# Buffer counts in the expert phase: depth of the weight prefetch ring and of the one-hot tiles that build the token lists

A Trainium2 kernel in Tile, reviewed for correctness before it was run.

## The reference

~~~python
import jax, jax.numpy as jnp
from jax import lax
import numpy as np
D_MODEL = 1024
BATCH = 1
SEQ = 512
DEPTH = 1
ATTN_HEADS = 8
ATTN_HD = 64
ATTN_WIDTH = ATTN_HEADS * ATTN_HD
DILATED_PATTERNS = ((128, 1), (512, 4), (2048, 16))
ATTN_BLOCK = 128
DN_HEADS = 4
DN_KD = 128
DN_VD = 128
DN_QK_WIDTH = DN_HEADS * DN_KD
DN_V_WIDTH = DN_HEADS * DN_VD
DN_CONV_DIM = 2 * DN_QK_WIDTH + DN_V_WIDTH
CONV_K = 4
DN_CHUNK = 64
D_MIX = ATTN_WIDTH + DN_V_WIDTH
IN_SPLITS = (ATTN_WIDTH, 2 * ATTN_WIDTH, 3 * ATTN_WIDTH,
             3 * ATTN_WIDTH + DN_CONV_DIM,
             3 * ATTN_WIDTH + DN_CONV_DIM + DN_V_WIDTH,
             3 * ATTN_WIDTH + DN_CONV_DIM + DN_V_WIDTH + DN_HEADS)
IN_COLS = 3 * ATTN_WIDTH + DN_CONV_DIM + DN_V_WIDTH + 2 * DN_HEADS
N_EXPERTS = 32
TOP_K = 4
D_EXPERT = 1024
SWIGLU_LIMIT = 7.0
SWIGLU_ALPHA = 1.702
MOE_BLOCK = 128
NORM_EPS = 1e-6
kernel_name = 'hybrid_dilated_attn_gdn_moe_adaln'
def rms_norm(x, w):
    xf = x.astype(jnp.float32)
    y = xf * lax.rsqrt(jnp.mean(xf * xf, axis=-1, keepdims=True) + NORM_EPS)
    return (y * w.astype(jnp.float32)).astype(x.dtype)
def l2_norm(x):
    return x * lax.rsqrt(jnp.sum(x * x, axis=-1, keepdims=True) + NORM_EPS)
def modulate(x, w, shift, scale):
    return rms_norm(x, w) * (1 + scale[:, None, :]) + shift[:, None, :]
def dilated_branch(q, k, v, window, dilation):
    B, S, H, Dh = q.shape
    L = S // dilation
    span = window // dilation
    nb = -(-L // ATTN_BLOCK)
    Lp = nb * ATTN_BLOCK
    def to_sub(t):
        t = t.astype(jnp.float32).reshape(B, L, dilation, H, Dh).transpose(0, 2, 3, 1, 4)
        return jnp.pad(t, ((0, 0), (0, 0), (0, 0), (0, Lp - L), (0, 0)))
    def window_blocks(t):
        t = jnp.pad(t, ((0, 0), (0, 0), (0, 0), (ATTN_BLOCK, 0), (0, 0)))
        t = t.reshape(B, dilation, H, nb + 1, ATTN_BLOCK, Dh)
        return jnp.concatenate([t[:, :, :, :-1], t[:, :, :, 1:]], axis=-2)
    qb = to_sub(q).reshape(B, dilation, H, nb, ATTN_BLOCK, Dh)
    kw = window_blocks(to_sub(k))
    vw = window_blocks(to_sub(v))
    s = jnp.einsum('bdhnqe,bdhnke->bdhnqk', qb, kw) * (ATTN_HD ** -0.5)
    dist = (jnp.arange(ATTN_BLOCK)[:, None] + ATTN_BLOCK) - jnp.arange(2 * ATTN_BLOCK)[None, :]
    band = (dist >= 0) & (dist <= span)
    kpos = jnp.arange(nb)[:, None] * ATTN_BLOCK - ATTN_BLOCK + jnp.arange(2 * ATTN_BLOCK)[None, :]
    mask = band[None, :, :] & (kpos >= 0)[:, None, :]
    s = jnp.where(mask, s, -jnp.inf)
    m = jnp.max(s, axis=-1, keepdims=True)
    p = jnp.exp(s - m)
    den = jnp.sum(p, axis=-1)
    o = jnp.einsum('bdhnqk,bdhnke->bdhnqe', p, vw) / den[..., None]
    lse = m[..., 0] + jnp.log(den)
    o = o.reshape(B, dilation, H, Lp, Dh)[:, :, :, :L].transpose(0, 3, 1, 2, 4).reshape(B, S, H, Dh)
    lse = lse.reshape(B, dilation, H, Lp)[:, :, :, :L].transpose(0, 3, 1, 2).reshape(B, S, H)
    return o, lse
def dilated_attention(q, k, v):
    outs, lses = [], []
    for window, dilation in DILATED_PATTERNS:
        o, lse = dilated_branch(q, k, v, window, dilation)
        outs.append(o)
        lses.append(lse)
    wts = jax.nn.softmax(jnp.stack(lses, axis=0), axis=0)
    return jnp.einsum('gbsh,gbshe->bshe', wts, jnp.stack(outs, axis=0))
def causal_short_conv(x, w):
    S = x.shape[1]
    xp = jnp.pad(x, ((0, 0), (CONV_K - 1, 0), (0, 0)))
    y = w[CONV_K - 1] * x
    for j in range(CONV_K - 1):
        y = y + w[j] * xp[:, j:j + S]
    return y
def gated_delta_rule(q, k, v, g, beta):
    B, S, H, Dk = q.shape
    Dv = v.shape[-1]
    C = DN_CHUNK
    N = S // C
    q = l2_norm(q) * (Dk ** -0.5)
    k = l2_norm(k)
    def chunk(t):
        return jnp.swapaxes(t.reshape((B, N, C, H) + t.shape[3:]), 2, 3)
    qc, kc, vc, gc, bc = chunk(q), chunk(k), chunk(v), chunk(g), chunk(beta)
    gc = jnp.cumsum(gc, axis=-1)
    tril = jnp.tril(jnp.ones((C, C), dtype=bool))
    strict = jnp.tril(jnp.ones((C, C), dtype=bool), -1)
    decay = jnp.exp(jnp.where(tril, gc[..., :, None] - gc[..., None, :], -jnp.inf))
    kb = kc * bc[..., None]
    vb = vc * bc[..., None]
    a_low = jnp.where(strict, jnp.einsum('bnhie,bnhje->bnhij', kb, kc) * decay, 0.0)
    lhs = a_low + jnp.eye(C, dtype=jnp.float32)
    u = lax.linalg.triangular_solve(lhs, vb, left_side=True, lower=True)
    w = lax.linalg.triangular_solve(lhs, kb * jnp.exp(gc)[..., None], left_side=True, lower=True)
    intra = jnp.einsum('bnhie,bnhje->bnhij', qc, kc) * decay
    q_dec = qc * jnp.exp(gc)[..., None]
    k_dec = kc * jnp.exp(gc[..., -1:] - gc)[..., None]
    g_last = jnp.exp(gc[..., -1])
    def step(state, xs):
        qd, kd, u_i, w_i, intra_i, gl = xs
        v_new = u_i - jnp.einsum('bhce,bhef->bhcf', w_i, state)
        o = jnp.einsum('bhce,bhef->bhcf', qd, state) + jnp.einsum('bhij,bhjf->bhif', intra_i, v_new)
        state = state * gl[..., None, None] + jnp.einsum('bhce,bhcf->bhef', kd, v_new)
        return state, o
    xs = tuple(jnp.moveaxis(t, 1, 0) for t in (q_dec, k_dec, u, w, intra, g_last))
    state0 = jnp.zeros((B, H, Dk, Dv), jnp.float32)
    _, o = lax.scan(step, state0, xs)
    return o.transpose(1, 0, 3, 2, 4).reshape(B, S, H, Dv)
def hybrid_mixer(h, w_in, conv_w, A_log, dt_bias, dn_norm_w, w_out):
    B, S, _ = h.shape
    proj = h @ w_in
    aq, ak, av, dqkv, dz, db, da = jnp.split(proj, IN_SPLITS, axis=-1)
    shp_a = (B, S, ATTN_HEADS, ATTN_HD)
    attn_out = dilated_attention(aq.reshape(shp_a), ak.reshape(shp_a), av.reshape(shp_a))
    attn_out = attn_out.reshape(B, S, ATTN_WIDTH).astype(h.dtype)
    dqkv = jax.nn.silu(causal_short_conv(dqkv, conv_w)).astype(jnp.float32)
    dq, dk, dv = jnp.split(dqkv, (DN_QK_WIDTH, 2 * DN_QK_WIDTH), axis=-1)
    g = -jnp.exp(A_log.astype(jnp.float32)) * jax.nn.softplus(da.astype(jnp.float32) + dt_bias.astype(jnp.float32))
    beta = jax.nn.sigmoid(db.astype(jnp.float32))
    o = gated_delta_rule(dq.reshape(B, S, DN_HEADS, DN_KD), dk.reshape(B, S, DN_HEADS, DN_KD),
                         dv.reshape(B, S, DN_HEADS, DN_VD), g, beta)
    o = rms_norm(o, dn_norm_w) * jax.nn.silu(dz.astype(jnp.float32).reshape(B, S, DN_HEADS, DN_VD))
    dn_out = o.reshape(B, S, DN_V_WIDTH).astype(h.dtype)
    return jnp.concatenate([attn_out, dn_out], axis=-1) @ w_out
def clamped_swiglu(hgu):
    gate, up = jnp.split(hgu, 2, axis=-1)
    gate = jnp.minimum(gate, SWIGLU_LIMIT)
    up = jnp.clip(up, -SWIGLU_LIMIT, SWIGLU_LIMIT)
    return gate * jax.nn.sigmoid(SWIGLU_ALPHA * gate) * (up + 1)
def routed_moe(h, w_router, b_router, w1, b1, w2, b2):
    B, S, D = h.shape
    T = B * S
    xt = h.reshape(T, D)
    logits = (xt @ w_router + b_router).astype(jnp.float32)
    top_v, top_e = lax.top_k(logits, TOP_K)
    gates = jax.nn.softmax(top_v, axis=-1)
    A = T * TOP_K
    e_flat = top_e.reshape(A)
    tok_flat = jnp.repeat(jnp.arange(T, dtype=jnp.int32), TOP_K)
    g_flat = gates.reshape(A)
    order = jnp.argsort(e_flat)
    se, stok, sg = e_flat[order], tok_flat[order], g_flat[order]
    counts = jnp.zeros((N_EXPERTS,), jnp.int32).at[e_flat].add(1)
    padded = (counts + MOE_BLOCK - 1) // MOE_BLOCK * MOE_BLOCK
    pend = jnp.cumsum(padded)
    pstart = pend - padded
    cstart = jnp.cumsum(counts) - counts
    dest = pstart[se] + (jnp.arange(A, dtype=jnp.int32) - cstart[se])
    P = A + N_EXPERTS * MOE_BLOCK
    NB = P // MOE_BLOCK
    row_tok = jnp.zeros((P,), jnp.int32).at[dest].set(stok)
    row_gate = jnp.zeros((P,), jnp.float32).at[dest].set(sg)
    block_exp = jnp.minimum(jnp.searchsorted(pend, jnp.arange(NB) * MOE_BLOCK, side='right'),
                            N_EXPERTS - 1).astype(jnp.int32)
    xs = xt[row_tok].reshape(NB, MOE_BLOCK, D)
    def expert_block(args):
        xb, e = args
        return clamped_swiglu(xb @ w1[e] + b1[e]) @ w2[e] + b2[e]
    yb = lax.map(expert_block, (xs, block_exp)).reshape(P, D)
    y = jnp.zeros((T, D), h.dtype).at[row_tok].add(yb * row_gate[:, None].astype(yb.dtype))
    return y.reshape(B, S, D)
def setup_inputs(seed: int = 0) -> dict:
    key = jax.random.key(seed)
    ks = jax.random.split(key, 20)
    D, L, E, F = D_MODEL, DEPTH, N_EXPERTS, D_EXPERT
    nrm = jax.random.normal
    return {
        'x': nrm(ks[0], (BATCH, SEQ, D), jnp.float32),
        'c': nrm(ks[1], (BATCH, D), jnp.float32),
        'w_ada': nrm(ks[2], (L, D, 6 * D), jnp.float32) * (0.5 * D ** -0.5),
        'b_ada': nrm(ks[3], (L, 6 * D), jnp.float32) * 0.02,
        'norm1_w': 1.0 + 0.05 * nrm(ks[4], (L, D), jnp.float32),
        'w_in': nrm(ks[5], (L, D, IN_COLS), jnp.float32) * (D ** -0.5),
        'conv_w': nrm(ks[6], (L, CONV_K, DN_CONV_DIM), jnp.float32) * 0.5,
        'A_log': jnp.log(jax.random.uniform(ks[7], (L, DN_HEADS), jnp.float32, 1.0, 16.0)),
        'dt_bias': jax.random.uniform(ks[8], (L, DN_HEADS), jnp.float32, -4.5, -2.5),
        'dn_norm_w': 1.0 + 0.05 * nrm(ks[9], (L, DN_VD), jnp.float32),
        'w_out': nrm(ks[10], (L, D_MIX, D), jnp.float32) * (D_MIX ** -0.5),
        'norm2_w': 1.0 + 0.05 * nrm(ks[11], (L, D), jnp.float32),
        'w_router': nrm(ks[12], (L, D, E), jnp.float32) * (D ** -0.5),
        'b_router': nrm(ks[13], (L, E), jnp.float32) * 0.01,
        'w1': nrm(ks[14], (L, E, D, 2 * F), jnp.float32) * (D ** -0.5),
        'b1': nrm(ks[15], (L, E, 2 * F), jnp.float32) * 0.01,
        'w2': nrm(ks[16], (L, E, F, D), jnp.float32) * (F ** -0.5),
        'b2': nrm(ks[17], (L, E, D), jnp.float32) * 0.01,
        'final_norm_w': 1.0 + 0.05 * nrm(ks[18], (D,), jnp.float32),
    }
def reference(x, c, w_ada, b_ada, norm1_w, w_in, conv_w, A_log, dt_bias, dn_norm_w, w_out,
              norm2_w, w_router, b_router, w1, b1, w2, b2, final_norm_w):
    cond = jax.nn.silu(c)
    for l in range(DEPTH):
        mod = cond @ w_ada[l] + b_ada[l]
        shift1, scale1, gate1, shift2, scale2, gate2 = jnp.split(mod, 6, axis=-1)
        h = modulate(x, norm1_w[l], shift1, scale1)
        x = x + gate1[:, None, :] * hybrid_mixer(h, w_in[l], conv_w[l], A_log[l], dt_bias[l],
                                                 dn_norm_w[l], w_out[l])
        h = modulate(x, norm2_w[l], shift2, scale2)
        x = x + gate2[:, None, :] * routed_moe(h, w_router[l], b_router[l], w1[l], b1[l], w2[l], b2[l])
    return rms_norm(x, final_norm_w)
_drawn_inputs = setup_inputs
def setup_inputs(seed=0):
    import zlib
    import numpy as np
    out = dict(_drawn_inputs(seed))
    spreads = {}
    factors = {'norm1_w': 3.339,
     'dn_norm_w': 4.469,
     'b_router': 30.47,
     'b1': 64.0,
     'b2': 64.0,
     'norm2_w': 5.017}
    for name, (base, spread) in spreads.items():
        noise = np.random.default_rng([zlib.crc32(name.encode()), seed]).standard_normal(out[name].shape)
        drawn = base * np.exp(spread * noise) if base else spread * noise
        out[name] = __import__('jax').numpy.asarray(drawn.astype(out[name].dtype))
    for name, factor in factors.items():
        out[name] = (out[name] * factor).astype(out[name].dtype)
    return out
~~~

## The kernel before

This version passed the check below.

Parts that the change does not touch are left out, as marked.

~~~python
from contextlib import ExitStack, contextmanager
import math
import concourse.bass as bass
import concourse.tile as tile
from concourse import mybir
from concourse._compat import with_exitstack
F32 = mybir.dt.float32
F32R = mybir.dt.float32r
BF16 = mybir.dt.bfloat16
I32 = mybir.dt.int32
U32 = mybir.dt.uint32
AF = mybir.ActivationFunctionType
OP = mybir.AluOpType
AX = mybir.AxisListType
PSUM = bass.MemoryType.PSUM
DRAM = bass.MemoryType.DRAM
P = 128
T = 512
NTB = T // P
D = 1024
KT = D // P
NEG = -1.0e30
EPS = 1e-6
ALPHA = 1.702
GATE_MAX = 7.0 * ALPHA / (1.0 + math.exp(-7.0 * ALPHA))
Z0, DK0, DQ0, DV0 = 3072, 2048, 1536, 2560
ROOM = [128, 128, 64, 64, 96, 64, 64, 192, 32, 96, 32, 160, 64, 64, 128, 64, 128, 64, 96, 64, 96, 64, 96, 32, 96, 64, 96, 64,
        32, 96, 64, 64]
SLOTS = sorted(range(2, 32), key=lambda i: -ROOM[i]) + [0, 1]
ROUNDS = [[(2, o) for o in range(0, r - 63, 64)] + ([(4, r - 32)] if r % 64 else []) for r in ROOM]
COLS, RG = [], []
# ... lines 32 to 35 left out
def tile_block(ctx: ExitStack, tc, x, c, w_ada, b_ada, norm1_w, w_in, conv_w, A_log, dt_bias, dn_norm_w,
               w_out, norm2_w, w_router, b_router, w1, b1, w2, b2, final_norm_w, tab, out):
    nc = tc.nc
    V, S, G, PE = nc.vector, nc.scalar, nc.gpsimd, nc.tensor
# ... lines 40 to 42 left out
    const = ctx.enter_context(tc.tile_pool(name="const", bufs=1))
    dram = ctx.enter_context(tc.tile_pool(name="dram", bufs=1, space=DRAM))
    psx = ctx.enter_context(ExitStack())
    psm = psx.enter_context(tc.tile_pool(name="psm", bufs=1, space=PSUM))
    wp = ctx.enter_context(tc.tile_pool(name="wp", bufs=1, reuse_waits="tile"))
    wx = ctx.enter_context(ExitStack())
    ws = wx.enter_context(tc.tile_pool(name="ws", bufs=1, reuse_waits="tile"))
    mp = wx.enter_context(tc.tile_pool(name="mp", bufs=1))
    hx = ctx.enter_context(ExitStack())
    hp = hx.enter_context(tc.tile_pool(name="hp", bufs=1))
    ex = ctx.enter_context(ExitStack())
    ep = ex.enter_context(tc.tile_pool(name="ep", bufs=1, side="right"))
    def rawtile():
        return wp.tile([P, 2080], F32, name="raw", bufs=2)
    def bank(name, n=4):
        return psm.tile([P, n, 512 // n], F32, name=name, tag="x", bufs=6)
    flat = lambda t: t.rearrange("p a b -> p (a b)")
    def behind(i, name):
        tc.add_manual_dep(i, name, mybir.DependencyInfo(mybir.DependencyClass.NoSync, mybir.DependencyReason.DATA),
# ... lines 62 to 75 left out
    ident = const.tile([P, P], F32, name="ident")
    nc.sync.dma_start(ident, tab[:, 0:P])
    rows = ep.tile([120, P], F32, name="rows")
# ... lines 79 to 83 left out
    xn = ep.tile([P, NTB, D], F32, name="xn")
    for b in range(NTB):
        nc.sync.dma_start(xn[:, b], x[b * P:(b + 1) * P, :])
    ones = const.tile([P, P], F32, name="ones")
    V.memset(ones, 1.0)
    epsc = const.tile([P, 1], F32, name="epsc")
    V.memset(epsc, EPS)
    mhalf = const.tile([P, 16], F32, name="mhalf")
    V.memset(mhalf, -0.5)
    cols = const.tile([P, 120], F32, name="cols")
    cond = const.tile([P, KT], F32, name="cond")
# ... lines 95 to 99 left out
    hH = hp.tile([P, KT, T], F32R, name="hH")
    hL = hp.tile([P, KT, T], F32R, name="hL")
    xT = ep.tile([P, KT, T], F32, name="xT")
    st = const.tile([P, 16], F32, name="st")
# ... lines 104 to 115 left out
    def split(t, n, eng=V, pool=ws):
        wh = pool.tile([P, 2080], F32R, name="wH", bufs=2 if pool is ws else 1)[:, :n]
        wl = pool.tile([P, 2080], F32R, name="wL", bufs=2 if pool is ws else 1)[:, :n]
# ... lines 119 to 129 left out
    mod1 = const.tile([P, 16], F32, name="mod1")
    a1 = const.tile([P, KT], F32, name="a1")
    pz = [bank("z_ps", 1) for b in range(NTB)]
    first = [psm.tile([P, 512], F32, name="mm", bufs=2) for j in range(2)]
    def modulation(k0, n):
        w, m = n * P, 16 // n
        acc = ep.tile([P, 2, w], F32, name="acc", tag="acc2", bufs=2)
        for kk in range(0, KT, m // 2):
            r = ep.tile([P, 2048], F32, name="raw0", bufs=3).rearrange("p (k s n) -> p k s n", s=2, n=w)
# ... lines 139 to 191 left out
    wh, wl = (ws.tile([P, 2080], F32R, name=n, bufs=2)[:, :2048] for n in ("wH", "wL"))
# ... lines 193 to 209 left out
    tabc = const.tile([P, 165], F32, name="tabc")
# ... lines 211 to 213 left out
    tabb = ep.tile([P, 3, P], F32, name="tabb", tag="acc2", bufs=2)
    nc.sync.dma_start(tabb, tab[:, 1152:1536].rearrange("p (i n) -> p i n", i=3))
    beforeb = const.tile([P, P], BF16, name="beforeb")
    iotaS = const.tile([P, P], BF16, name="iotaS")
    onesb = const.tile([P, P], BF16, name="onesb")
    sel = const.tile([P, 32], BF16, name="sel")
# ... lines 220 to 222 left out
    ab = const.tile([P, 8], F32, name="ab")
    S.dma_start(ab[:, 0:4], A_log.to_broadcast([P, 4]))
    S.dma_start(ab[:, 4:8], dt_bias.to_broadcast([P, 4]))
    wr = const.tile([P, KT, 32], F32, name="wr")
    nc.sync.dma_start(wr, w_router[0].rearrange("(k p) e -> p k e", p=P))
    br = const.tile([P, 32], F32, name="br")
# ... lines 229 to 231 left out
    dn = dx_.enter_context(tc.tile_pool(name="dn", bufs=1, side="right", reuse_waits="tile"))
    tabm = dn.tile([P, 1024], F32, name="tabm")
    G.dma_start(tabm, tab[:, 128:1152])
    negm = dn.tile([P, P], BF16, name="negm")
    identb = dn.tile([P, P], BF16, name="identb")
    negf = dn.tile([P, P], F32, name="dnw")
# ... lines 238 to 243 left out
    def tw(name):
        return dn.tile([P, 4, P], F32, name=name, tag="tw", bufs=11)
    def by_channel(wu, j):
        wh, wl = wu
        ps = psm.tile([P, 512], F32, name="mm", bufs=2)
# ... lines 249 to 254 left out
    def by_token(wu, b, w):
        wh, wl = wu
        ps = psm.tile([P, 512], F32, name="mm", bufs=2)
# ... lines 258 to 263 left out
    zs = dn.tile([P, NTB, 512], F32, name="zs")
    ba = const.tile([P, NTB, 8], F32, name="ba")
# ... lines 266 to 277 left out
    vtok = dn.tile([P, NTB, 4, P], F32, name="vtok")
    ktok = dn.tile([P, NTB, 4, P], F32, name="ktok")
    qT = dn.tile([P, 4, T], F32, name="qT")
    kT = mp.tile([P, 4, T], F32, name="kT", tag="kX")
    sn = const.tile([P, 3, 8, NTB], F32, name="sn")
# ... lines 283 to 361 left out
    dnw = dn.tile([P, P], F32, name="dnw")
    nc.sync.dma_start(dnw, dn_norm_w.to_broadcast([P, P]))
    sm = const.tile([P, 6, 16], F32, name="sm")
    beta, gg, beg = sm[:, 0], sm[:, 1], sm[:, 2]
    sp = const.tile([P, 4, 16], F32, name="sp")
# ... lines 367 to 389 left out
    BT = mp.tile([P, 16, P], F32, name="BT")
    IT = dn.tile([P, 16, P], F32, name="IT")
# ... lines 392 to 410 left out
    NB, BS, HC = 4, 32, 16
    da = dram.tile([16, NB, BS, BS], F32, name="da")
    db = dram.tile([16, P], F32, name="db")
    dx = dram.tile([16, NB, BS, BS], F32, name="dx")
    pb = bank("pb")
    PE.transpose(pb[:16, 0], beta, ident)
    X = mp.tile([P, 16, P], F32, name="X", tag="kX")
# ... lines 418 to 421 left out
    blk = dn.tile([P, 2, BS, HC], F32, name="blk", tag="av1")
# ... lines 423 to 444 left out
    for u in range(2):
        for base, dst in ((0, aq), (512, ak)):
            wu = take(2)
            for j in range(2):
                ps = by_channel(wu, j)
                t = dn.tile([P, T], F32, name="aqk", bufs=2) if u == j == 1 else mp.tile([P, T], F32, name="aqk", tag="h", bufs=8)
# ... lines 451 to 456 left out
        av.append(dn.tile([P, NTB, 256], F32, name=f"av{u}"))
# ... lines 458 to 472 left out
    bcp = wx.enter_context(tc.tile_pool(name="bcp", bufs=1, reuse_waits="tile"))
    bc = bcp.tile([P, 3 * D], F32, name="bc")
    gate2 = const.tile([P, D], F32, name="gate2")
# ... lines 476 to 499 left out
    ap = apx.enter_context(tc.tile_pool(name="ap", bufs=1, reuse_waits="tile"))
    st_ = [dn.tile([P, 4, P], F32, name=f"st{i}") for i in range(2)]
    on = vtok
    kd = ap.tile([P, NTB - 1, 4, P], F32, name="kd")
# ... lines 504 to 506 left out
    def delta():
# ... lines 508 to 513 left out
        def finish(ch, o4, r):
            cs = slice(ch * P, (ch + 1) * P)
            V.tensor_tensor(o4, o4, r, op=OP.mult)
            if ch == 0:
                mD.extend(mp.tile([P, 4, T], F32R, name=n, tag=t) for n, t in (("mHd", "BT"), ("mLd", "kX")))
# ... lines 519 to 604 left out
                V.tensor_tensor(oq, pq, bc_(sm[:, 3], ch), op=OP.mult)
                V.tensor_tensor(on[:, ch], oq, po, op=OP.add)
            else:
                S.copy(on[:, ch], po)
            yield
            o4 = on[:, ch]
            t = tw("osq")
            for h in range(4):
                S.activation(t[:, h], o4[:, h], AF.Square, accum_out=so[:, 0, ch * 4 + h:ch * 4 + h + 1])
            V.tensor_scalar(so[:, 1, ns], so[:, 0, ns], 1.0 / P, EPS, op0=OP.mult, op1=OP.add)
            G.tensor_tensor(so[:, 2, ns], so[:, 1, ns], mhalf[:, :4], op=OP.pow)
            G.tensor_tensor(flat(o4), flat(o4), zs[:, ch, :512], op=OP.mult)
            yield
            late_.append((ch, o4, so[:, 2, ns, None].to_broadcast([P, 4, P])))
            if ch:
                finish(*late_.pop(0))
        finish(*late_.pop(0))
        for h in range(4):
            mH[4 + h], mL[4 + h] = mD[0][:, h], mD[1][:, h]
    def item(p, b, po):
        u, j = p // 2, p % 2
        n = P * (b + 1)
        prs = []
        for hh in range(2):
            rs = slice(64 * hh, 64 * hh + 64)
            ps = flat(bank("ps"))
            PE.matmul(ps[:, :n], aq[p][rs, b * P:b * P + P], ak[p][rs, :n], start=True, stop=True)
            pr = ap.tile([P, T], F32, name="pr", bufs=4)
            sc = ap.tile([P, 4], F32, name="sc", bufs=6)
            V.tensor_tensor_reduce(out=pr[:, :n], in0=nab[:, T - n:], in1=ps[:, :n], scale=1.0,
                                   scalar=3.0e38, op0=OP.add, op1=OP.min, accum_out=sc[:, 0:1])
            S.activation(pr[:, :n], pr[:, :n], AF.Exp, bias=sc[:, 0:1], scale=-1.0, accum_out=sc[:, 1:2])
            prs.append((pr, sc))
        yield
        for hh, (pr, sc) in enumerate(prs):
            V.reciprocal(sc[:, 2:3], sc[:, 1:2])
            if hh:
                S.mul(pr[:, :n], pr[:, :n], sc[:, 2:3])
            else:
                V.tensor_scalar(pr[:, :n], pr[:, :n], sc[:, 2:3], None, op0=OP.mult)
        yield
        pts = []
        for hh in range(2):
            pt = bank("pt")
            for i in range(b + 1):
                PE.transpose(pt[:, i], prs[hh][0][:, i * P:i * P + P], ident)
            pT = ap.tile([P, 4, P], F32, name="pT", bufs=4)
            S.copy(pT[:, :b + 1], pt[:, :b + 1])
            pts.append(pT)
        yield
        for i in range(b + 1):
            for hh in range(2):
                PE.matmul(po[64 * hh:64 * hh + 64, b], av[u][:, i, j * P + 64 * hh:j * P + 64 * hh + 64], pts[hh][:, i],
                          start=(i == 0), stop=(i == b))
        if b == NTB - 1:
            mH[p] = mp.tile([P, T], F32R, name="mH", tag="h", bufs=8)
            mL[p] = mp.tile([P, T], F32R, name="mL", tag="h", bufs=8)
            S.copy(mH[p], flat(po))
            V.tensor_tensor(mL[p], flat(po), mH[p].bitcast(F32), op=OP.subtract)
    def attention():
        live = []
        for s in range(19):
            if s < 16:
                if s % 4 == 0:
                    po = bank("po")
                live.append(item(s // 4, s % 4, po))
            for g in reversed(live):
                next(g, None)
            live = live[-3:]
            yield
    def router():
        psb = bank("psb", 1)
        a2c = const.tile([P, KT], F32, name="a2c")
        for half in range(2):
            pt = bank("pt")
            for i in range(4):
                PE.transpose(pt[:, i], shift2[:, (half * 4 + i) * P:(half * 4 + i + 1) * P], ident)
            rT = tw("rT")
            S.copy(rT, pt)
            yield
            for i in range(4):
                k = half * 4 + i
                PE.matmul(psb[:, 0, :32], rT[:, i], wr[:, k], start=(k == 0), stop=(k == KT - 1))
            pt = bank("pt")
            for i in range(4):
                PE.transpose(pt[:, i], a2[:, (half * 4 + i) * P:(half * 4 + i + 1) * P], ident)
            V.tensor_copy(a2c[:, half * 4:half * 4 + 4], pt[:, :, 0])
            yield
        V.tensor_tensor(br, psb[:, 0, :32], br, op=OP.add)
        V.tensor_tensor(wr, wr, a2c[:, :, None].to_broadcast([P, KT, 32]), op=OP.mult)
    def merge(*gens):
        n = max(c for _, c in gens)
        got = [0.0] * len(gens)
        for s in range(n):
            for i, (g, c) in enumerate(gens):
                got[i] += c / n
                while got[i] >= 1.0 - 1e-9:
                    got[i] -= 1.0
                    next(g, None)
        for g, _ in gens:
            for _ in g:
                pass
    merge((delta(), 34), (attention(), 21), (router(), 2))
    apx.close()
    dx_.close()
    late = ctx.enter_context(tc.tile_pool(name="late", bufs=1, side="right", reuse_waits="tile"))
    op_ = wx.enter_context(tc.tile_pool(name="op", bufs=1, reuse_waits="tile"))
    E, HB, NR = 32, 64, 6
    NL, NM = 6, 6
    seq = [0]
    def rawx():
        s = seq[0] % (2 + NL + NM)
        seq[0] += 1
        if NL <= s < NL + 2:
            return rawtile()[:, :2048]
        pool, n = (late, NL) if s < NL else (moe, NM)
        return pool.tile([P, 2048], F32, name="raw", bufs=n)
    W = {}
    def load(which, e, src, upto=8, after=None):
        ts = W.setdefault((which, e), [])
        for i in range(len(ts), min(upto, 8 if which == 1 else 4)):
            t = rawx()
            if after is not None:
                G.tensor_copy(t[0:1, 0:1], after)
            if which == 1:
                nc.sync.dma_start(t, src[i * P:(i + 1) * P, :])
            else:
                nc.sync.dma_start(t.rearrange("p (k n) -> p k n", k=2),
                                  src[2 * i * P:2 * (i + 1) * P, :].rearrange("(k p) n -> p k n", p=P))
            ts.append(t)
    x1 = [op_.tile([P, D], F32, name=f"x1_{b}") for b in range(NTB)]
    for b in range(NTB):
        nc.sync.dma_start(x1[b], x[b * P:(b + 1) * P, :])
    h2d = dram.tile([T, D], F32, name="h2d")
    yd = dram.tile([T, D], F32, name="yd")
    lg = late.tile([P, NTB, E], F32, name="lg")
    s2 = late.tile([P, NTB, 8], F32, name="s2")
    mx8 = late.tile([P, NTB, 8], F32, name="mx8")
    ix8 = late.tile([P, NTB, 8], U32, name="ix8")
    ge = late.tile([P, NTB, 4], F32, name="ge")
    ixf = late.tile([P, NTB, 4], F32, name="ixf")
    o4 = late.tile([P, 2, NTB, 4, E], F32, name="o4", tag="o4")
    oh4, og4 = o4[:, 0], o4[:, 1]
    mkb = late.tile([P, 2, NTB, E], BF16, name="mkb")
    gt = late.tile([P, 2, NTB, E], F32, name="gt")
    by_e = lambda t: t.rearrange("p k e -> p e k")
    b1s = late.tile([P, 2048], BF16, name="b1s")
    b2s = late.tile([P, 1024], F32R, name="b2s")
    for i in range(4):
        f, ns = (oh4, og4)[i % 2].rearrange("p b k e -> p (b k e)"), slice(i * 512, i * 512 + 512)
        for p in range(3):
            nc.sync.dma_start(f[p * 32:p * 32 + 32], b1[0][:, ns])
        if i > 1:
            G.tensor_scalar(f[:96], f[:96], 1.0, None, op0=OP.add)
        S.copy(b1s[:96, ns], f[:96])
        V.tensor_tensor(f[:96], f[:96], b1s[:96, ns], op=OP.subtract)
        q = op_.tile([P, 512], BF16, name="junk")
        S.copy(q[:96], f[:96])
        S.copy(b1s[32:64, ns], q[32:64])
        V.tensor_tensor(b1s[64:96, ns], f[64:96], q[64:96], op=OP.subtract)
    for i in range(2):
        f, ns = flat(op_.tile([P, 4, P], F32, name="hT", bufs=2)), slice(i * 512, i * 512 + 512)
        for p in range(3):
            nc.sync.dma_start(f[p * 32:p * 32 + 32], b2[0][:, ns])
        G.tensor_tensor(f[:96], f[:96], gate2[:96, ns], op=OP.mult)
        S.mul(b2s[:96, ns], f[:96], ALPHA)
        V.scalar_tensor_tensor(b2s[32:64, ns], f[32:64], ALPHA, b2s[32:64, ns].bitcast(F32), op0=OP.mult, op1=OP.subtract)
    plg = psm.tile([P, NTB, E], F32, name="plg", tag="x", bufs=6)
    def proj(u, b):
        bs = slice(b * P, b * P + P)
        cs = slice(u * 256, u * 256 + 256)
        wh, wl = wo[u]
        ps = psm.tile([P, 512], F32, name="mm", bufs=2)[:, :256]
        for k in range(8):
            PE.matmul(ps, mH[k][:, bs], wh[:, k], start=(k == 0), stop=False)
            PE.matmul(ps, mH[k][:, bs], wl[:, k], start=False, stop=False)
            PE.matmul(ps, mL[k][:, bs], wh[:, k], start=False, stop=(k == 7))
        t = op_.tile([P, 256], F32, name="gm", bufs=2)
        V.tensor_tensor(t, ps, gate1[:, cs], op=OP.mult)
        V.tensor_tensor(x1[b][:, cs], x1[b][:, cs], t, op=OP.add)
    def route_half(b, half, between=lambda: None):
        xh = x1[b][:, half * 512:half * 512 + 512]
        S.activation(op_.tile([P, 512], BF16, name="junk"), xh, AF.Square, accum_out=s2[:, b, half:half + 1])
        pt = bank("pt")
        for i in range(4):
            PE.transpose(pt[:, i], xh[:, i * P:(i + 1) * P], ident)
        hT = op_.tile([P, 4, P], F32, name="hT", bufs=2)
        (S.copy if half else V.tensor_copy)(hT, pt)
        between()
        for i in range(4):
            PE.matmul(plg[:, b], hT[:, i], wr[:, half * 4 + i], start=(b == 0 and half == 0 and i == 0),
                      stop=(b == NTB - 1 and half == 1 and i == 3), skip_group_check=True)
    def gates_of(b):
        V.tensor_scalar(ge[:, b], mx8[:, b, 0:4], mx8[:, b, 0:1], None, op0=OP.subtract)
        S.activation(ge[:, b], ge[:, b], AF.Exp, accum_out=s2[:, b, 2:3])
        V.reciprocal(s2[:, b, 3:4], s2[:, b, 2:3])
        V.tensor_scalar(ge[:, b], ge[:, b], s2[:, b, 3:4], 1.0 / ALPHA, op0=OP.mult, op1=OP.mult)
        V.tensor_tensor(og4[:, b], oh4[:, b], ge[:, b, :, None].to_broadcast([P, 4, E]), op=OP.mult)
        V.tensor_reduce(out=gt[:, 0, b], in_=by_e(og4[:, b]), axis=AX.X, op=OP.add)
    XA, stored = {}, []
    def scaled(b, c0, c1):
        if c0 == 0:
            XA[b] = op_.tile([P, D], F32, name="xa", bufs=4)
        G.tensor_tensor(XA[b][:, c0:c1], x1[b][:, c0:c1], a2[:, c0:c1], op=OP.mult)
    def top4(b, between=lambda: None):
        route_half(b, 1, between)
        V.tensor_tensor(s2[:, b, 4:5], s2[:, b, 0:1], s2[:, b, 1:2], op=OP.add)
        V.tensor_scalar(s2[:, b, 5:6], s2[:, b, 4:5], 1.0 / D, EPS, op0=OP.mult, op1=OP.add)
        G.tensor_tensor(s2[:, b, 6:7], s2[:, b, 5:6], mhalf[:, :1], op=OP.pow)
        scaled(b, 768, D)
        if b == NTB - 1:
            store(b)
        V.scalar_tensor_tensor(lg[:, b], plg[:, b], s2[:, b, 6:7], br, op0=OP.mult, op1=OP.add)
        V.max(out=mx8[:, b], in_=lg[:, b])
        V.max_index(out=ix8[:, b], in_max=mx8[:, b], in_values=lg[:, b])
        V.tensor_copy(ixf[:, b], ix8[:, b, 0:4])
        V.tensor_tensor(oh4[:, b], iotaE[:, None, :].to_broadcast([P, 4, E]),
# ... lines 822 to 824 left out
    def store(b):
        x1b, xa = x1[b], XA[b]
        V.scalar_tensor_tensor(xa, xa, s2[:, b, 6:7], shift2, op0=OP.mult, op1=OP.add)
        Q = nc.sync if b >= 2 else S
# ... lines 829 to 836 left out
    pos0 = late.tile([P, NTB, 2], F32, name="pos0")
# ... lines 838 to 840 left out
    OH = {}
    def first_place(b):
# ... lines 843 to 846 left out
        OH[b] = op_.tile([P, P], F32, name="oh0", bufs=4)
        V.tensor_scalar(OH[b], iotaS, pos0[:, b, 0:1], None, op0=OP.is_equal)
    def first_rows(b):
        if b == 0:
            xacc.extend(psm.tile([P, 512], F32, name="mm", bufs=2).rearrange("p (k s) -> p k s", k=4) for _ in range(2))
        for k in range(KT):
            PE.matmul(xacc[k // 4][:, k % 4], XA[b][:, k * P:(k + 1) * P], OH[b], start=(b == 0 and k % 4 == 0),
                      stop=(b == NTB - 1 and k % 4 == 3), skip_group_check=True)
    prefetch(NL)
    for b in range(NTB):
        proj(0, b)
    wo_split(wo_raw[0])
    for b in range(NTB):
        proj(1, b)
        route_half(b, 0)
    wo_split(wo_raw[1])
    proj(2, 0)
    scaled(0, 0, 768)
    proj(2, 1)
    scaled(1, 0, 768)
    prefetch(NL + 2)
    proj(3, 0)
    top4(0)
    store(0)
    gates_of(0)
    proj(3, 1)
    top4(1)
    store(1)
    gates_of(1)
    rec0 = late.tile([P, NTB, 2, 6], BF16, name="rec0")
    def init_rec(r):
        n = r.shape[2]
        G.tensor_copy(r[:, :, :, 0], pcol[:, 0:1, None].to_broadcast([P, NTB, n]))
        for b in range(NTB):
            G.memset(r[:, b, :, 1], float(b - NTB))
        G.memset(r[:, :, :, 2], 1.0)
    init_rec(rec0)
    proj(2, 2)
    scaled(2, 0, 768)
    proj(3, 2)
    proj(2, 3)
    with in_order(V, G):
        top4(2)
        scaled(3, 0, 768)
        proj(3, 3)
        for b in range(3):
            first_place(b)
        store(2)
        top4(3, lambda: first_rows(0))
        first_rows(1)
        first_rows(2)
        first_place(3)
        first_rows(3)
    wx.close()
    moe = ctx.enter_context(tc.tile_pool(name="moe", bufs=1, reuse_waits="tile"))
    tabs = moe.tile([P, 64], F32, name="tabs")
    nc.sync.dma_start(tabs, tab[:, 1701:1765])
    slots, room = tabs[:, 0:E], tabs[:, E:2 * E]
    prefetch(NL + 4)
    with tc.issue_after(stored[-1]):
        prefetch(NL + 6)
    x0 = moe.tile([P, KT, P], F32, name="x0")
    with in_order(S, V):
        for half, pt in enumerate(xacc):
            (xlast := S.copy(x0[:, half * 4:half * 4 + 4], pt))
    XT = {c: (x0, 1, o) for c, (_, o) in zip(COLS[0], ROUNDS[0])}
    psx.close()
    ps2 = ctx.enter_context(tc.tile_pool(name="ps2", bufs=1, space=PSUM, reuse_waits="tile"))
    AL = []
    def accumulator():
        AL.append(ps2.tile([P, 512], F32, name="acc", bufs=6))
        return AL[-1]
    def accumulators(rounds, bsel):
        accs = []
        for g, _ in rounds:
            ac = [accumulator() for _ in range(2 if g == 2 else 1)]
            w, r = D // g, P // g
            for j, a in enumerate(ac):
                for n in range(g):
                    b = b1s[:96].rearrange("p (a c) -> p a c", a=2)[:, j:j + 3 - len(ac), n * w:n * w + w]
                    PE.matmul(a[n * r:n * r + r].rearrange("p (a c) -> p a c", c=w), bsel(r), b, start=True, stop=False,
                              skip_group_check=True)
            accs.append(ac)
        return accs
    def sel_of(i):
        t = sel if i < 2 else selp
        return lambda r: t[:96, i:i + 1].to_broadcast([96, r])
    ACC = [accumulators(ROUNDS[0], sel_of(0))]
    idx = late.tile([P, len(RG)], U32, name="idx")
    gate = late.tile([P, len(RG)], F32, name="gate")
    part = {2: hmask[:, 1:2], 4: selF[:, 32:33]}
    gate2s, iotas = {}, {}
    for g, w in ((2, 512), (4, 256)):
        r = P // g
        gate2s[g] = moe.tile([P, w], F32, name=f"gate2_{g}")
        iotas[g] = moe.tile([P, g, r], BF16, name=f"iota{g}")
        G.tensor_copy(iotas[g], iotaS[:, None, 0:r].to_broadcast([P, g, r]))
        for n in range(g):
            S.copy(gate2s[g][n * r:n * r + r], gate2[n * r:n * r + r, n * w:n * w + w])
    def positions(i):
        pp = ps2.tile([P, NTB, E], F32, name="tr", bufs=2)
        for b in range(NTB):
            for a in range(b + 1):
                PE.matmul(pp[:, b], beforeb if a == b else onesb, mkb[:, i, a], start=(a == 0), stop=(a == b))
        return pp
    def gate_parts(r, g):
        for i in range(3):
            V.tensor_copy(r[..., 3 + i], g)
            if i < 2:
                V.tensor_tensor(g, g, r[..., 3 + i], op=OP.subtract)
    def fill_lists(rounds, pos_of, rec_of, ix, go, gates=None):
        n = len(rounds)
        ohs, sl = {}, moe.tile([P, n, 6], F32, name="sl", tag="sl", bufs=2)
        for c0, c1 in ((0, 3), (3, 6)) if gates else ((0, 6),):
            if c0:
                gates()
            pl = ps2.tile([P, n, 6], F32, name="tr", bufs=2)
            for i, (g, o) in enumerate(rounds):
                if c0 == 0:
                    oh = ohs[i] = moe.tile([P, NTB, P], BF16, name="oh", bufs=4)
                    for b in range(NTB):
                        if o:
                            V.tensor_scalar(oh[:, b], flat3(iotas[g]), pos_of(i, b), float(-o), op0=OP.subtract, op1=OP.is_equal)
                        else:
                            V.tensor_scalar(oh[:, b], flat3(iotas[g]), pos_of(i, b), None, op0=OP.is_equal)
                for b in range(NTB):
                    PE.matmul(pl[:, i, c0:c1], ohs[i][:, b], rec_of(i, b)[:, c0:c1], start=(b == 0), stop=(b == NTB - 1))
            V.tensor_copy(sl[:, :, c0:c1], pl[:, :, c0:c1])
            if c0 == 0:
                f = moe.tile([P, 2, n], F32, name="slf", tag="slf", bufs=2)
                V.scalar_tensor_tensor(f[:, 0], sl[:, :, 1], 128.0, sl[:, :, 0], op0=OP.mult, op1=OP.add)
                V.tensor_scalar(f[:, 1], sl[:, :, 2], pcol[:, 1:2], pcol[:, 2:3], op0=OP.mult, op1=OP.add)
                V.tensor_tensor(f[:, 0], f[:, 0], f[:, 1], op=OP.add)
                for i, (g, _) in enumerate(rounds):
                    V.tensor_scalar(ix[:, i:i + 1], f[:, 0, i:i + 1], float(g), part[g], op0=OP.mult, op1=OP.add)
        V.tensor_reduce(out=go, in_=sl[:, :, 3:6], axis=AX.X, op=OP.add)
    flat3 = lambda t: t.rearrange("p a b -> p (a b)")
    g0 = late.tile([P, NTB, 2], F32, name="g0")
    def first_gates():
        gates_of(NTB - 2)
        gates_of(NTB - 1)
        V.tensor_copy(g0, gt[:, 0, :, 0:2])
        gate_parts(rec0, g0)
    n01 = len(ROUNDS[0] + ROUNDS[1])
    of01 = [0] * len(ROUNDS[0]) + [1] * len(ROUNDS[1])
    with in_order(V):
        fill_lists(RG[:n01], lambda i, b: pos0[:, b, of01[i]:of01[i] + 1], lambda i, b: rec0[:, b, of01[i]], idx[:, :n01],
                   gate[:, :n01], first_gates)
    rec = moe.tile([P, NTB, E, 6], BF16, name="rec")
    oe_ = moe.tile([P, 8 * E], F32, name="order").rearrange("p (i e) -> p i e", e=E)
    ev = moe.tile([P, 2, NR, E], F32, name="ev")
    NX = 4
    xg = [moe.tile([P, 512], F32, name=f"xg{i}") for i in range(NX)]
    for t in xg:
        z = S.mul(t.rearrange("p (a b) -> p a b", a=4), ident[:, None, :].to_broadcast([P, 4, P]), 0.0)
        behind(z.ins, xlast.ins.name)
    def transposed(src, name, g):
        m = 8 // g
        xs = moe.tile([P, 4, P], F32, name=name + "S", bufs=4 if name == "x" else 3)
        pt = ps2.tile([P, 4, P], F32, name="tr", bufs=2)
        for j in range(m):
            tc.keep_in_program_order(PE.transpose(pt[:, j], src[:, j * P:(j + 1) * P], ident))
        S.copy(xs[:, :m], pt[:, :m])
        return xs, g, 0
    XG, UT, AT = {}, {}, {}
    def gather(key, g, ix, t):
        t = t[:, :D // g]
        G.indirect_dma_start(out=t, out_offset=None, in_=h2d.rearrange("t (h d) -> (t h) d", h=g),
                             in_offset=bass.IndirectOffsetOnAxis(ap=ix, axis=0), bounds_check=g * T - 1, oob_is_err=False)
        XG[key] = t
    def of_channels(x, k, r):
        xs, g, o = x
        m = 8 // g
        return xs[:, k, o:o + r] if g == 1 else xs[:, k % m, k // m * r:k // m * r + r]
    def up(keys, rounds, tiles, bsel):
        xs = [XT.pop(c) for c in keys]
        accs = ACC.pop() if ACC else accumulators(rounds, bsel)
        for k, t in enumerate(tiles):
            order = list(zip(rounds, xs, accs))
            for (g, _), x, ac in order[::-1] if k % 2 else order:
                w, r = D // g, P // g
                for j, a in enumerate(ac):
                    for n in range(g):
                        m = t.rearrange("p (a c) -> p a c", a=2)[:, j:j + 3 - len(ac), n * w:n * w + w]
                        PE.matmul(a[n * r:n * r + r].rearrange("p (a c) -> p a c", c=w), of_channels(x, k, r), m, start=False,
                                  stop=(k == KT - 1), skip_group_check=True)
        for key, (g, _), ac in zip(keys, rounds, accs):
            w = D // g
            gl, li = (ac[0], ac[1]) if g == 2 else (ac[0][:, :w], ac[0][:, w:])
            sg = moe.tile([P, 512], F32, name="sg", bufs=2)[:, :w]
            ut = moe.tile([P, 512], F32, name="ut", bufs=3)[:, :w]
            S.activation(sg, gl, AF.Silu, scale=ALPHA)
            V.tensor_scalar(ut, li, -6.0, 8.0, op0=OP.max, op1=OP.min)
            V.scalar_tensor_tensor(ut, sg, GATE_MAX, ut, op0=OP.min, op1=OP.mult)
            UT[key] = ut
    def down(keys, rounds, tiles, ix, go, between=lambda i: None, last=False, first=False):
        as_ = [AT.pop(c) for c in keys]
        accs = [accumulator() for _ in rounds]
        for i, t in enumerate(tiles):
            order = list(zip(rounds, as_, accs))
            for (g, _), x, ac in order[::-1] if i % 2 else order:
                w, r = D // g, P // g
                for j in range(2):
                    k = 2 * i + j
                    for n in range(g):
                        PE.matmul(ac[n * r:n * r + r, :w], of_channels(x, k, r), t[:, j * D + n * w:j * D + n * w + w],
                                  start=(k == 0), stop=(k == KT - 1), skip_group_check=True)
            if i < 3:
                between(i)
        for q, ((g, _), py) in enumerate(zip(rounds, accs)):
            if last:
                add_rows(py, go[:, q:q + 1], ix[:, q:q + 1], first)
                continue
            w = D // g
            y = moe.tile([P, 512], F32, name="y", tag="y", bufs=3)[:, :w]
            V.scalar_tensor_tensor(y, py[:, :w], go[:, q:q + 1], gate2s[g], op0=OP.mult, op1=OP.mult)
            G.indirect_dma_start(out=yd.rearrange("t (h d) -> (t h) d", h=g),
                                 out_offset=bass.IndirectOffsetOnAxis(ap=ix[:, q:q + 1], axis=0), in_=y, in_offset=None,
                                 bounds_check=g * T - 1, oob_is_err=False, compute_op=OP.add)
    RES = {}
    def residual():
        for name, pool in (("res", moe), ("out", late)):
            ts = [pool.tile([P, 2048], F32, name="raw", bufs=NM if pool is moe else NL) for _ in range(2)]
            RES[name] = [ts[b // 2][:, b % 2 * D:b % 2 * D + D] for b in range(NTB)]
        for b in range(NTB):
            nc.sync.dma_start(RES["res"][b], yd[b * P:(b + 1) * P, :])
        RES["p2"] = [accumulator() for _ in range(2)]
        for n in range(2):
            bias2(RES["p2"][n], 1, n)
    def gates_by_expert():
        g4 = late.tile([P, 2048], F32, name="raw", bufs=NL)[:, :NTB * 3 * E].rearrange("p (b a e) -> p b a e", b=NTB, a=3)
        for b in range(NTB):
            G.tensor_copy(g4[:, b], gt[:, 0, b, None, :].to_broadcast([P, 3, E]))
        gT = moe.tile([P, 2048], F32R, name="raw", bufs=NM)[:96, :T]
        pt = flat(ps2.tile([P, 4, P], F32, name="tr", bufs=2))[:96]
# ... lines 1082 to 1088 left out
    def add_rows(py, gcol, ix, first):
        ixb = moe.tile([P, 1 + NTB], F32, name="ixb")
        V.tensor_copy(ixb[:, NTB:], ix)
        V.tensor_scalar(ixb[:, NTB:], ixb[:, NTB:], part[2], 0.5, op0=OP.subtract, op1=OP.mult)
        one = moe.tile([P, NTB, P], F32R, name="one")
# ... lines 1094 to 1096 left out
        y = moe.tile([P, D], F32, name="ylast", tag="big")
        yh, yl = (moe.tile([P, 512], F32R, name=n, tag="y", bufs=3) for n in ("yh", "yl"))
# ... lines 1099 to 1106 left out
        acc = [[flat(ps2.tile([P, 4, P], F32, name="tr", bufs=2)) for _ in range(2)], RES["p2"][:2], others[:2], others[2:]]
        fx = moe.tile([P, 3, 2 * NTB], F32, name="fx")
# ... lines 1109 to 1147 left out
    pc = ps2.tile([P, E], F32, name="tr", bufs=2)
# ... lines 1149 to 1151 left out
    cmp = moe.tile([P, E, E], F32, name="cmp", tag="big")
# ... lines 1153 to 1159 left out
    pe = late.tile([P, 1], F32, name="pe")
    V.scalar_tensor_tensor(t, esel, 1.0, r, op0=OP.mult, op1=OP.mult, accum_out=pe)
    selq = late.tile([P, E], F32, name="selq")
    selp = late.tile([P, E], BF16, name="selp")
    V.tensor_scalar(selq, iotaE, pe, None, op0=OP.is_equal)
    V.tensor_copy(selp, selq)
    pi = ps2.tile([P, E], F32, name="tr", bufs=2)
    PE.matmul(pi, pcol[0:E, 0:1].to_broadcast([E, P]), selq[0:E], start=True, stop=True)
    ei = late.tile([P, E], I32, name="ei")
# ... lines 1169 to 1184 left out
    posm = late.tile([P, NTB, E], F32, name="posm")
    place(posm, mkb[:, 1], positions(1))
    gate_parts(rec, gt[:, 1])
    fnw = late.tile([P, D], F32, name="fnw", tag="o4")
# ... lines 1189 to 1213 left out
    for s, (what, i) in enumerate(steps):
# ... lines 1215 to 1243 left out
        if i == 12:
            pc = ps2.tile([P, E], F32, name="tr", bufs=2)
            for b in range(NTB):
                PE.matmul(pc, onesb, mkb[:, 1, b], start=(b == 0), stop=(b == NTB - 1))
            fl = moe.tile([P, NR, E], F32, name="fl")
            over = moe.tile([P, E], F32, name="over")
# ... lines 1250 to 1252 left out
            cu = [moe.tile([P, NR * E], F32, name=f"cu{z}") for z in range(2)]
# ... lines 1254 to 1261 left out
            nov = late.tile([P, 1], I32, name="nov")
# ... lines 1263 to 1265 left out
            cj = late.tile([P, 1], F32, name="cj")
            V.memset(cj, 0.0)
    def round_of(j):
        tmp = moe.tile([P, 1024], F32, name="o_tmp", tag="big")
# ... lines 1270 to 1272 left out
        o = moe.tile([P, 2], F32, name="o_er")
# ... lines 1274 to 1277 left out
        ej = moe.tile([P, 1], I32, name="o_ei")
# ... lines 1279 to 1284 left out
        rv = moe.tile([P, NTB, 6], BF16, name="o_rv")
# ... lines 1286 to 1289 left out
        sv = moe.tile([P, 1], BF16, name="o_sv")
# ... lines 1291 to 1293 left out
        ix, go = moe.tile([P, 1], U32, name="o_ix"), moe.tile([P, 1], F32, name="o_go")
# ... lines 1295 to 1323 left out
_INS = ["x", "c", "w_ada", "b_ada", "norm1_w", "w_in", "conv_w", "A_log", "dt_bias", "dn_norm_w", "w_out", "norm2_w",
        "w_router", "b_router", "w1", "b1", "w2", "b2", "final_norm_w"]
def kernel(**inputs):
# ... lines 1327 to 1331 left out
    for name in _INS:
        a = np.ascontiguousarray(inputs[name])
        arrays["in_" + name] = a
        args.append(nc.dram_tensor("in_" + name, a.shape, mybir.dt.from_np(a.dtype), kind="ExternalInput").ap())
    arrays["in_tab"] = tables()
    args.append(nc.dram_tensor("in_tab", arrays["in_tab"].shape, F32, kind="ExternalInput").ap())
    args.append(nc.dram_tensor("out_0", (1, T, D), F32, kind="ExternalOutput").ap())
# ... lines 1339 to 1343 left out
~~~

## The change

The change gives the expert phase one more 8 KiB weight buffer by raising `NM` from 6 to 7. The ring that `rawx` walks then holds 15 tiles instead of 14, and weight loads can run further ahead of the matmuls. Two of the four one-hot `oh` buffers in `fill_lists` are given up to pay part of the space. The arithmetic is meant to stay the same.

~~~diff
--- before.py
+++ after.py
@@ -709,9 +709,9 @@
     dx_.close()
     late = ctx.enter_context(tc.tile_pool(name="late", bufs=1, side="right", reuse_waits="tile"))
     op_ = wx.enter_context(tc.tile_pool(name="op", bufs=1, reuse_waits="tile"))
     E, HB, NR = 32, 64, 6
-    NL, NM = 6, 6
+    NL, NM = 6, 7
     seq = [0]
     def rawx():
         s = seq[0] % (2 + NL + NM)
         seq[0] += 1
@@ -962,9 +962,9 @@
                 gates()
             pl = ps2.tile([P, n, 6], F32, name="tr", bufs=2)
             for i, (g, o) in enumerate(rounds):
                 if c0 == 0:
-                    oh = ohs[i] = moe.tile([P, NTB, P], BF16, name="oh", bufs=4)
+                    oh = ohs[i] = moe.tile([P, NTB, P], BF16, name="oh", bufs=2)
                     for b in range(NTB):
                         if o:
                             V.tensor_scalar(oh[:, b], flat3(iotas[g]), pos_of(i, b), float(-o), op0=OP.subtract, op1=OP.is_equal)
                         else:
~~~

## The check

The check is the build for the chip, then a run in the instruction-level simulator with its race detector on. The run must end, and the outputs must be finite and agree with the reference within bounds. The ways it can end:

A. it passes
B. a data race: two accesses to the same memory (SBUF, PSUM or DRAM) that nothing orders, a PSUM bank conflict among them
C. a semaphore race: a wait that different increments can meet, or an increment or clear that is not ordered with a wait and can change what the wait sees
D. deadlock or hang: instructions wait on each other for ever, whether the build finds the cycle, the simulator stops, or the run times out
E. NaN or inf turns up in an output or on the way
F. wrong values: finite, but they differ from the reference by more than the check allows
G. a read of memory that was never written or still holds another tile's data, or an access out of bounds
H. the build refuses the kernel: no space, an operand or instruction that the hardware rules do not allow, or a check of the builder such as low-precision accumulation
I. the chip stops the program with an error

## The review, before the run

**One-hot tiles in `fill_lists` (least trusted).** `oh` now has two slots, so the question is how many `oh` tiles are live at once.

- The first call passes `RG[:n01]` with `n01 = len(ROUNDS[0] + ROUNDS[1])`. `ROOM[0]` and `ROOM[1]` are both 128, and each gives rounds (2,0) and (2,64). So n01 = 4.
- That call also passes `first_gates`, so the loop runs two passes, (0,3) and (3,6). `oh` tiles are created only when `c0 == 0`. They are kept in `ohs` and read again in the second pass by `PE.matmul(pl[:, i, c0:c1], ohs[i][:, b], ...)`. All four are therefore live until that pass, and four slots were exactly enough.

With two slots, the events go as follows:

1. `ohs[0]` and `ohs[1]` take both slots.
2. The first vector write of `ohs[2]` needs the slot of `ohs[0]`. That slot is released only after the last reader of `ohs[0]`, its second-pass matmul.
3. The second-pass matmul reads `rec_of(i, b)[:, 3:6]`, which is `rec0[..., 3:6]`. `gate_parts(rec0, g0)` writes it with `V.tensor_copy(r[..., 3 + i], g)`, inside `gates()`.
4. The whole call stands under `with in_order(V)`. On the vector queue those copies come after the writes of `ohs[2]` and `ohs[3]`, and after `V.tensor_copy(sl[:, :, c0:c1], ...)` of the first pass.

So `ohs[2]` waits for the second-pass matmul of `ohs[0]`, that matmul waits for `gate_parts`, and `gate_parts` waits for `ohs[2]`. This is a cycle.

Without the order on V, the scheduler might have moved the gate work and the early second-pass matmuls ahead. The body of `in_order` is not shown, but its name and use leave little doubt that it fixes the vector order. The first-pass `sl` copy closes the same ring, because it needs the matmuls of all four rounds. A slot cycle is found when the kernel is built.

**Later `fill_lists` calls.** Calls without `gates` take the single pass (0,6). Each `oh` is finished after its own four matmuls, so two slots rotate safely.

**Space.** `NM` adds 8192 bytes per partition and `oh` returns 2 × 1024, a net 6144. The visible tiles alive in the expert phase, before the change, are roughly:

- `const`: 9.8 kB
- `wp`: 16.6 kB
- `late`: 65.5 kB
- `moe`: 113 kB if `sl` stays small

That makes about 205.3 kB, and about 211.4 kB after the change. The Trainium skill, "SBUF — State Buffer", gives about 208 KiB usable, which is 212,992 bytes. It fits narrowly. A later list call with about 44 rounds would enlarge `sl` and `slf` by some 2.6 kB and overflow. This is the main rival outcome.

**Weight ring.** `rawx` takes `seq[0] % (2 + NL + NM)`, and both the modulus and `bufs=n` come from the same constants. With 15 steps, positions 0–5 go to `late`, 6–7 to `wp` and 8–14 to `moe`, matching 6, 2 and 7 slots. `residual` and `gates_by_expert` also use `NM` for the `raw` tag, so the counts agree. `prefetch(NL + 6)` asks for 12 tiles, below 15.

**PSUM.** `pl` uses tag `tr` with two slots. The second-pass tile can take the other slot once earlier users are done. Nothing changed here.

**Races and semaphores.** Slot reuse and waits are generated from tile accesses, and the change adds no manual synchronisation.

**Uninitialised reads.** `rec0[..., 3:6]` is written before its only reads, and the first pass reads columns 0–2, which `init_rec` fills.

**Values.** Shapes, dtypes and operation order are untouched, so no numerical change is expected.

Chances: A 5%, B 1%, C 1%, D 81%, E 1%, F 1%, G 1%, H 8%, I 1%.

Forecast: D

## The result

The version deadlocked.

~~~text
DeadlockException: Deadlock detected!
Tile fnw_4048 (needed by I-4049, InstDMACopy from kernel.py::1189) is waiting for a slot of tag 'o4' of pool 'late' (bufs=1); all of that tag's slots are held by o4_3049.
Tile oh_3902 (needed by I-3903, InstTensorScalarPtr from kernel.py::971) is waiting for a slot of tag 'oh' (without tag= or offset=, a tile's tag is its name) of pool 'moe' (bufs=2); all of that tag's slots are held by oh_3884, oh_3893.
If the tiles on a line above must be live at the same time, raise bufs= for their tag or give some of them another tag.
  line 1339, in kernel: with tile.TileContext(nc) as tc:
~~~

## The repair

A later version passed the same check. Against the failing version:

~~~diff
--- before.py
+++ after.py
@@ -957,19 +957,19 @@
     def fill_lists(rounds, pos_of, rec_of, ix, go, gates=None):
         n = len(rounds)
         ohs, sl = {}, moe.tile([P, n, 6], F32, name="sl", tag="sl", bufs=2)
         for c0, c1 in ((0, 3), (3, 6)) if gates else ((0, 6),):
             if c0:
                 gates()
             pl = ps2.tile([P, n, 6], F32, name="tr", bufs=2)
             for i, (g, o) in enumerate(rounds):
                 if c0 == 0:
-                    oh = ohs[i] = moe.tile([P, NTB, P], BF16, name="oh", bufs=2)
+                    oh = ohs[i] = moe.tile([P, NTB, P], BF16, name="oh", bufs=4)
                     for b in range(NTB):
                         if o:
                             V.tensor_scalar(oh[:, b], flat3(iotas[g]), pos_of(i, b), float(-o), op0=OP.subtract, op1=OP.is_equal)
                         else:
                             V.tensor_scalar(oh[:, b], flat3(iotas[g]), pos_of(i, b), None, op0=OP.is_equal)
                 for b in range(NTB):
                     PE.matmul(pl[:, i, c0:c1], ohs[i][:, b], rec_of(i, b)[:, c0:c1], start=(b == 0), stop=(b == NTB - 1))
             V.tensor_copy(sl[:, :, c0:c1], pl[:, :, c0:c1])
             if c0 == 0:
@@ -996,19 +996,19 @@
     oe_ = moe.tile([P, 8 * E], F32, name="order").rearrange("p (i e) -> p i e", e=E)
     ev = moe.tile([P, 2, NR, E], F32, name="ev")
     NX = 4
     xg = [moe.tile([P, 512], F32, name=f"xg{i}") for i in range(NX)]
     for t in xg:
         z = S.mul(t.rearrange("p (a b) -> p a b", a=4), ident[:, None, :].to_broadcast([P, 4, P]), 0.0)
         behind(z.ins, xlast.ins.name)
     def transposed(src, name, g):
         m = 8 // g
-        xs = moe.tile([P, 4, P], F32, name=name + "S", bufs=4 if name == "x" else 3)
+        xs = moe.tile([P, 4, P], F32, name=name + "S", bufs=3)
         pt = ps2.tile([P, 4, P], F32, name="tr", bufs=2)
         for j in range(m):
             tc.keep_in_program_order(PE.transpose(pt[:, j], src[:, j * P:(j + 1) * P], ident))
         S.copy(xs[:, :m], pt[:, :m])
         return xs, g, 0
     XG, UT, AT = {}, {}, {}
     def gather(key, g, ix, t):
         t = t[:, :D // g]
         G.indirect_dma_start(out=t, out_offset=None, in_=h2d.rearrange("t (h d) -> (t h) d", h=g),
~~~

## Which parts matter

Each of these was run through the same check:

- only the part of the repair at lines 966 to 966 (from `oh = ohs[i] = moe.tile([P, NTB, P], BF16, name="oh", bufs=2)`) of the failing version: was refused by the build ("ValueError: Not enough space for pool "moe" with 118.96875 kb per partition, max_allocated=0 in MemoryType.SB. There was 118.125 kb per partition left /   Pool allocated at kernel.py:901 /   line 1340, in kernel: tile_block(tc, *args)")
- only the part of the repair at lines 1005 to 1005 (from `xs = moe.tile([P, 4, P], F32, name=name + "S", bufs=4 if name == "x" e`) of the failing version: deadlocked, as before

## Why

**The fault.** The line at fault is `oh = ohs[i] = moe.tile([P, NTB, P], BF16, name="oh", bufs=2)`. It gives two slots to tiles of which the first call of `fill_lists` keeps four alive.

**How many are live.** `ROOM[0]` and `ROOM[1]` are both 128, so `ROUNDS[0] + ROUNDS[1]` has four rounds, with offsets 0, 64, 0, 64. This call passes `first_gates`, so it makes two passes, `((0, 3), (3, 6))`. Each `oh` tile is made in the first pass and read again in the second by `PE.matmul(pl[:, i, c0:c1], ohs[i][:, b], ...)`. No `oh` is released before its second-pass matmuls.

**Matching the message.** One first-pass trip makes one tile, four `V.tensor_scalar` and four `PE.matmul`, nine in all. `oh_3884`, `oh_3893` and `oh_3902` are nine apart, so they fit trips 0, 1 and 2. Line 971 is the branch for `o` equal to 0, and round 2 has offset 0.

**The cycle.** In code order:
1. Trips 0 and 1 write `oh_3884` and `oh_3893`, which take both slots.
2. I-3903, on the vector engine, must write `oh_3902` and finds no slot.
3. Later in the code, `gates()` runs `gates_of` and then `gate_parts(rec0, g0)`, which writes `rec0[..., 3:6]` on V.
4. Later still, the second-pass matmuls read the first two `oh` tiles together with `rec0` columns 3 to 5, and so release the slots.

The waiter is step 2 and the holders are the tiles of step 1. Their release needs step 4, which needs step 3. Under `with in_order(V)`, step 3 stands behind step 2 on V.

**The other line.** `fnw_4048` is a later tile that waits for the single `o4` slot. The `o4` tile comes earlier, and `gates_of` for the last two blocks, called in `first_gates`, still has to read and write it. That wait therefore follows from the `oh` cycle. Lines left out may hold further users of `o4`.

**The repair.** Two lines changed, and the part runs separate them.

- Line 966, back to `bufs=4`, cures the deadlock: each of the four tiles has its own slot, so I-3903 waits for no slot. Alone it was refused: `moe` needed 118.96875 kb with 118.125 kb left, 0.84375 kb too much.
- Line 1005 cuts the tag `xS` from four slots to three. A slot is 4 × 128 × 4 = 2048 bytes, which brings the demand to 116.96875 kb. Alone the version deadlocked as before, so this line only pays for space.

Neither line passed alone with `NM` at 7. `NM = 7` stays in the passing version and no `raw` tile stands in the message, so it is not part of the cycle. It creates the need for space that the two `oh` slots were helping to meet. Nor was space the failing version's fault: two `oh` slots of 1024 bytes fewer than the refused build is again 116.96875 kb, and it got past the point of that refusal.

**Not settled.** The body of `in_order` is left out. Whether two slots would schedule without it, and whether three would do, is not run.

## On a chip

No program comes out, since the cycle is found while the kernel is built, so this fault never reaches a chip. Waits of the same shape written by hand would hang there: the Trainium skill, "Debugging Trainium Hangs", names an unsatisfiable set of dependencies or semaphore waits as a cause of hangs. That case is not run.

## The review in hindsight

The forecast was right, and so was the cause. The deciding step was to set the tile's creation, under `c0 == 0`, against its last read in the (3,6) pass: "All four are therefore live until that pass, and four slots were exactly enough." Following `rec0[..., 3:6]` back to `gate_parts` on the ordered vector queue then closed the cycle, and the tool reported the third `oh` tile, as the review had counted.

The space estimate also held up: "It fits narrowly" agrees with 116.96875 kb against 118.125 kb. The rival it kept open, "about 44 rounds would enlarge `sl` and `slf` by some 2.6 kB and overflow", took the 44 rounds that `ROOM` and `ROUNDS` give for the other slots and assumed that one call handles them all, a call that no printed line shows. The failing build was not refused for space.

One thing was not followed: the wait of `fnw` on tag `o4`. `fnw = late.tile([P, D], F32, name="fnw", tag="o4")` shares a single slot with the tile behind `oh4` and `og4`, which `first_gates` still uses. It follows from the same cycle and does not alter the verdict.

## What to carry to other kernels

Before cutting `bufs` of a tag, find the last reader of each tile, not the nearest one. A tile kept in a dictionary and read again in a second pass stays live until that second read. If the second read needs work that stands, on an ordered engine, behind the write of the next tile of that tag, too few slots make a cycle. When the cut was made to pay for another buffer, take the space from a tag that has slots to spare: here one slot less of `xS` paid, and the two slots of `oh` could not.
